# A change to a kernel

A Trainium2 kernel in raw Bass. Each change is traced through the code before it is run; then its result is given, and at the end why.

## The inputs

From the reference program:

~~~python
D_MODEL = 2048
BATCH = 1
SEQ = 256
DEPTH = 1
D_CONV = 512
N_CONV_GROUPS = 4
D_ATT = 1024
N_HEADS = 8
HEAD_DIM = 128
D_CFM = 512
N_CFM_GROUPS = 4
D_MIX = D_CONV + D_ATT + D_CFM
D_IN = 3 * D_CONV + 3 * D_ATT + 2 * D_CFM
SHORT_CONV_W = 3
CFM_CONV_W = 31
MOBA_BLOCK = 256
MOBA_TOPK = 3
Q_CHUNK = 64
N_GROUPS = 4
EXPERTS_PER_GROUP = 8
N_EXPERTS = N_GROUPS * EXPERTS_PER_GROUP
TOPK_IN_GROUP = 2
D_EXPERT = 512
ROW_BLOCK = 128
EPS = 1e-6
NEG = -1e30
kernel_name = 'hymba_parallel_conv_moba_conformer_hmoe'
_drawn_inputs = setup_inputs
def setup_inputs(seed: int = 0) -> dict:
    key = jax.random.key(seed)
    ks = jax.random.split(key, 20)
    L, D = DEPTH, D_MODEL
    def nrm(k, shape, scale):
        return jax.random.normal(k, shape, jnp.float32) * scale
    return {
        'x': nrm(ks[0], (BATCH, SEQ, D), 1.0),
        'norm1_g': 1.0 + nrm(ks[1], (L, D), 0.01),
        'w_in': nrm(ks[2], (L, D, D_IN), D ** -0.5),
        'conv_a_w': nrm(ks[3], (L, SHORT_CONV_W, D_CONV), SHORT_CONV_W ** -0.5),
        'conv_c_w': nrm(ks[4], (L, CFM_CONV_W, D_CFM), CFM_CONV_W ** -0.5),
        'conv_c_b': nrm(ks[5], (L, D_CFM), 0.01),
        'ln_c_g': 1.0 + nrm(ks[6], (L, D_CFM), 0.01),
        'ln_c_b': nrm(ks[7], (L, D_CFM), 0.01),
        'w_out': nrm(ks[8], (L, D_MIX, D), D_MIX ** -0.5),
        'norm2_g': 1.0 + nrm(ks[9], (L, D), 0.01),
        'router_g_w': nrm(ks[10], (L, D, N_GROUPS), D ** -0.5),
        'router_g_b': nrm(ks[11], (L, N_GROUPS), 0.01),
        'router_e_w': nrm(ks[12], (L, D, N_EXPERTS), D ** -0.5),
        'router_e_b': nrm(ks[13], (L, N_EXPERTS), 0.01),
        'w_gate': nrm(ks[14], (L, N_EXPERTS, D, D_EXPERT), D ** -0.5),
        'w_up': nrm(ks[15], (L, N_EXPERTS, D, D_EXPERT), D ** -0.5),
        'w_down': nrm(ks[16], (L, N_EXPERTS, D_EXPERT, D), D_EXPERT ** -0.5),
        'final_g': 1.0 + nrm(ks[17], (D,), 0.01),
    }
def setup_inputs(seed=0):
    import zlib
    import numpy as np
    out = dict(_drawn_inputs(seed))
    spreads = {}
    factors = {'norm1_g': 2.909,
     'conv_c_b': 3.441,
     'ln_c_g': 14.004,
     'ln_c_b': 49.054,
     'norm2_g': 3.218,
     'router_g_b': 8.883,
     'router_e_b': 19.693,
     'final_g': 180.779}
    for name, (base, spread) in spreads.items():
        noise = np.random.default_rng([zlib.crc32(name.encode()), seed]).standard_normal(out[name].shape)
        drawn = base * np.exp(spread * noise) if base else spread * noise
        out[name] = __import__('jax').numpy.asarray(drawn.astype(out[name].dtype))
    for name, factor in factors.items():
        out[name] = (out[name] * factor).astype(out[name].dtype)
    return out
~~~

## The kernel

This version passes the check below. Parts that the changes do not touch are left out, as marked.

~~~python
from contextlib import ExitStack
import concourse.bass as bass
from concourse import mybir
ALU = mybir.AluOpType
ACT = mybir.ActivationFunctionType
AX = mybir.AxisListType
F32 = mybir.dt.float32
F32R = mybir.dt.float32r
BF16 = mybir.dt.bfloat16
I32 = mybir.dt.int32
U32 = mybir.dt.uint32
P = 128
S = 256
T = S // P
D = 2048
C = D // P
NB = 512
J = NB // P
# ... lines 19 to 21 left out
GROUPS, PER_GROUP = 4, 8
# ... lines 23 to 29 stand in the diff
CM = C // STAGES
# ... lines 31 to 39 left out
QUARTERS = 4
BLOCKS = D // NB
# ... lines 42 to 51 left out
PIECE = C * NB // 2
# ... lines 53 to 58 left out
RETURNS = 2 * BLOCKS
# ... lines 60 to 65 left out
def hybrid_moe_program(nc, a, out):
    with ExitStack() as ctx:
        def sb(name, shape, dt=F32):
            return ctx.enter_context(nc.sbuf_tensor(name, shape, dt))
        def sem(name):
            return ctx.enter_context(nc.semaphore(name))
        x_tok = sb("x_tok", [P, T, D])
        with ExitStack() as early:
            bias_d = early.enter_context(nc.sbuf_tensor("bias_d", [P, 3 * P], F32))
# ... lines 75 to 87 stand in the diff
            w_hi = [early.enter_context(nc.sbuf_tensor(f"w_hi{i}", [P, CW], F32R)) for i in range(PARTS)]
            w_lo = [early.enter_context(nc.sbuf_tensor(f"w_lo{i}", [P, CW], F32R)) for i in range(PARTS)]
        ring = [sb(f"ring{k}", [P, PIECE]) for k in range(EARLY)]
# ... lines 91 to 102 left out
        def u3(at, a_, b_, pat="p (a b) -> p a b"):
# ... lines 104 to 115 left out
        sqT = u3(HC0, J, S)
# ... lines 117 to 128 stand in the diff
        y_rows = sb("y_rows", [P, HD])
# ... lines 130 to 132 left out
        before = sb("before", [P, P])
        g1 = sb("g1", [P, C])
# ... lines 135 to 141 stand in the diff
        gidx = sb("gidx", [P, T, GW], U32)
        eidx = sb("eidx", [P, T, GW], U32)
# ... lines 144 to 151 stand in the diff
        pos = sb("pos", [P, T, E])
        crowd_mask = sb("crowd_mask", [P, E])
        crowd_now = sb("crowd_now", [P, T, E])
# ... lines 155 to 176 stand in the diff
        def x_block(z, t, b):
# ... lines 178 to 183 left out
        bank = [ctx.enter_context(nc.psum_tensor(f"bank{i}", [P, NB], F32)) for i in range(8)]
# ... lines 185 to 212 left out
        index_ready = sem("index_ready")
        places_done = sem("places_done")
        sums_done = sem("sums_done")
        places_saved = sem("places_saved")
# ... lines 217 to 221 left out
        pool_step = sem("pool_step")
# ... lines 223 to 230 left out
        turned = sem("turned")
        short_tap = sem("short_tap")
        turned_dve = sem("turned_dve")
        turned_act = sem("turned_act")
# ... lines 235 to 247 left out
        y_act = sem("y_act")
# ... lines 249 to 269 left out
        tables_ready = sem("tables_ready")
# ... lines 271 to 276 left out
        win_ready = sem("win_ready")
# ... lines 278 to 282 left out
        y_dve = sem("y_dve")
# ... lines 284 to 287 left out
        scattered = sem("scattered")
# ... lines 289 to 308 left out
        SS, MS, RT_, RSTD = col(0, 2), col(2, 2), col(4, 2), col(6, 2)
# ... lines 310 to 312 left out
        SLOT = small[:, 48:52]
        KOV, NONE = small[:, 52:52 + OVER], small[:, 52 + OVER:52 + 2 * OVER]
        UPPER = slice(W_ROWS, 2 * W_ROWS)
# ... lines 316 to 325 left out
        def expert_pieces(e):
            gate, up, down = (a[n][0][bass.ds(e, 1)].rearrange("e (p x) n -> p (e x n)", p=P)
# ... lines 328 to 330 left out
        HALF = (slice(0, PART), slice(PART, PIECE))
# ... lines 332 to 341 left out
        def load(sp, b, chunks, first=0):
            for m, src in list(enumerate(chunks))[first:]:
                if not (isinstance(b, int) and b == 0):
                    sp.wait_ge(lo_made, chunk(4 * b + (m - 4)))
                dst = stage[m][:, :]
                if len(src.shape) == 3:
                    dst = dst.rearrange("p (c n) -> p c n", c=CM)
                sp.dma_start(dst, src).then_inc(w_loaded[m], 16)
        def split_hi(act, b, br, m):
# ... lines 351 to 353 left out
            nc.scalar.activation(w_hi[(br + m) % PARTS][:, :], stage[m][:, :], ACT.Copy).then_inc(hi_made, 1)
        def split_lo(dve, b, br, m):
            i = (br + m) % PARTS
            dve.wait_ge(hi_made, chunk(4 * b + m))
# ... lines 358 to 370 stand in the diff
        assert not {FINAL_SLOT, LEFT_SLOT, OUT_SLOT} & set(CROWD_SLOTS)
        IN_BANK, SECOND_BANK, FIRST_BACK = 0, 7, (1, 3, 6, 0)
        block = ctx.enter_context(nc.Block())
        @block.sync
        def _(sp):
# ... lines 376 to 404 left out
            first = expert_pieces(0)
# ... lines 406 to 436 left out
            def load_half(e, k, src, h):
                slot, part = slot_of(e, k), HALF[h]
# ... lines 439 to 459 left out
            sp.wait_ge(in_used, QUARTERS + 2)
# ... lines 461 to 468 stand in the diff
                    src = expert_pieces(e)
# ... lines 470 to 487 left out
            for half in range(2):
                for k in (down_first, down_last):
                    dst, piece = ring[slot_of(E - 1, k)][:, :], src[k]
                    dst, piece = (w.rearrange("p (x n) -> p x n", x=2)[:, :, half * HD:(half + 1) * HD] for w in (dst, piece))
                    sp.dma_start(dst, piece).then_inc(last_loaded[2 * half + k - down_first], 16)
            for k in range(PIECES):
                if slot_of(E - 2, k) == FINAL_SLOT:
                    wait_used(E - 2, k)
# ... lines 496 to 501 stand in the diff
                    sp.dma_start(ring[CROWD_SLOTS[k]][:, :], src).then_inc(crowd_loaded[k], 16)
# ... lines 503 to 525 left out
        def _(pool):
            step = [0]
            def link(ins):
                step[0] += 1
                ins.then_inc(pool_step, 1)
                pool.wait_ge(pool_step, step[0])
# ... lines 532 to 534 left out
            pool.affine_select(out=ident[:, :], in_=ident[:, :], compare_op=ALU.not_equal, fill=1.0,
                               base=0, pattern=[[-1, P]], channel_multiplier=1).then_inc(consts, 1)
            pool.iota(bias_d[:, 0:P], pattern=[[1, P]], base=0, channel_multiplier=-1,
                      allow_small_or_imprecise_dtypes=True)
            link(pool.iota(bias_d[:, P:3 * P], pattern=[[1, 2 * P]], base=-P, channel_multiplier=-1,
                           allow_small_or_imprecise_dtypes=True))
            pool.affine_select(out=bias_d[:, 0:P], in_=bias_d[:, 0:P], compare_op=ALU.is_ge, fill=MASKED,
                               base=0, pattern=[[-1, P]], channel_multiplier=1).then_inc(consts, 1)
            pool.affine_select(out=bias_d[:, P:3 * P], in_=bias_d[:, P:3 * P], compare_op=ALU.is_ge, fill=MASKED,
                               base=P, pattern=[[-1, 2 * P]], channel_multiplier=1).then_inc(consts, 1)
            link(pool.memset(before[:, :], 1.0))
            pool.affine_select(out=before[:, :], in_=before[:, :], compare_op=ALU.is_ge, fill=0.0,
                               base=-1, pattern=[[1, P]], channel_multiplier=-1).then_inc(consts, 1)
            pool.tensor_copy(ones_b[:, :], ones[:, :])
            pool.wait_ge(consts, 5)
            link(pool.tensor_copy(before_b[:, :], before[:, :]))
# ... lines 551 to 561 stand in the diff
            pool.memset(rbias[:, GROUPS:GW], MASKED)
            scale = g2r[:, :, :].rearrange("p b j -> p (b j)").unsqueeze(2)
            pool.tensor_tensor(rw[:, :, 0:GROUPS], rg.rearrange("p (c g) -> p c g", c=C),
                               scale.broadcast_to([P, C, GROUPS]), ALU.mult).then_inc(rw_ready, 1)
            pool.tensor_tensor(rw[:, :, GW:], re.rearrange("p (c g) -> p c g", c=C),
                               scale.broadcast_to([P, C, E]), ALU.mult).then_inc(rw_ready, 1)
# ... lines 568 to 573 left out
        def _(act):
            step = [0]
            def link(ins):
                step[0] += 1
                ins.then_inc(act_step, 1)
                act.wait_ge(act_step, step[0])
# ... lines 580 to 731 left out
            nc.scalar.activation(xT[:, 1, 0:NB // 2], bank[5][:, 0:NB // 2], ACT.Copy).then_inc(xT_half, 1)
# ... lines 733 to 738 left out
            nc.scalar.activation(Q2, DIFF, ACT.Exp).then_inc(gates_exp, 1)
# ... lines 740 to 747 stand in the diff
                nc.scalar.activation(silu_g[:, :], bank[at][0:W_ROWS, :], ACT.Silu,
                                     scale=root_row[0:W_ROWS, :]).then_inc(silu_done, 1)
            def turned_rows(t):
                act.wait_ge(gates_turned, t + 1)
                if not (isinstance(t, int) and t == 0):
                    act.wait_ge(scattered, RETURNS * t)
                nc.scalar.activation(gatesT[:, :], bank[4][:, 0:T * P], ACT.Copy).then_inc(gatesT_ready, 1)
                act.wait_ge(down_used, J * t + J)
                nc.scalar.activation(y_rows[:, 0:NB], bank[4][:, :], ACT.Copy).then_inc(y_act, 1)
            def expert_act(t, at=IN_BANK):
                silu_rows(t, at)
                window(t + 1)
                turned_rows(t)
            def sort_out(c):
                act.wait_ge(sorted_done, c + 1)
                nc.scalar.activation(x_sorted[:, c, :], bank[SORT_BANK[c % len(SORT_BANK)]][:, :], ACT.Copy,
                                     scale=g2[:, c:c + 1]).then_inc(sorted_act, 1)
            for c in range(1, C, 2):
# ... lines 766 to 781 stand in the diff
                                     accum_out=sq_final[:, h, n:n + 1]).then_inc(done, 1)
            def last_squares(half, order):
                for h, tile in order:
                    act.wait_ge(returned, RETURNS * (E - 1) + RETURNS // 2 + 4 * half + 2 * h + tile + 1)
# ... lines 786 to 790 left out
            for z in range(2):
                js = slice(2 * z, 2 * z + 2)
                nc.scalar.activation(silu_j[:, :, js], gate_j[:, :, js], ACT.Silu,
                                     scale=root_row[0:W_ROWS, :]).then_inc(silu_done if z else silu_half, 1)
            act.wait_ge(gates_turned, e + 1)
            act.wait_ge(scattered, RETURNS * e)
# ... lines 797 to 831 left out
        def _(dve):
            step = [0]
            def link(ins):
                step[0] += 1
                ins.then_inc(dve_step, 1)
                dve.wait_ge(dve_step, step[0])
# ... lines 838 to 934 left out
            def xv_out(m):
                if m == 1:
# ... lines 937 to 943 left out
                    for i in range(TAPS_A):
                        for j in range(J):
# ... lines 946 to 948 left out
                            else:
                                dve.wait_ge(short_tap, (i - 1) * J + j + 1)
                                ins = V.scalar_tensor_tensor(tmpT[:, j, :], zT[:, j, i:i + S], w, tmpT[:, j, :],
# ... lines 952 to 1065 left out
            def did(ins):
                route[0] += 1
                ins.then_inc(route_step, 1)
                return route[0]
            def after(n):
                dve.wait_ge(route_step, n)
            LAST = BLOCKS - 1
# ... lines 1073 to 1129 left out
            a1 = logits_of(1)
            after(a1)
            a1 = group_max(1)
            a0 = expert_index(0)
            after(a1)
            a1 = group_index(1)
            after(a1)
            a1 = other_group(1)
            mark_later(0)
            after(a1)
            a1 = mask_others(1)
            after(a1)
            a1 = expert_max(1)
            after(a1)
            a1 = expert_index(1)
# ... lines 1145 to 1151 left out
            V.tensor_tensor(DIFF, emax[:, :, 1], emax[:, :, 0], ALU.subtract).then_inc(gates_in, 1)
            after(chosen)
            for t in range(T):
                dve.wait_ge(places_done, t + 1)
                for k in range(2):
# ... lines 1157 to 1183 stand in the diff
                    V.tensor_scalar(of[:, t, 0:E], iota_row[:, 0:E], choice(t, 0), first, ALU.is_equal, ALU.mult)
                    n[t] = did(V.tensor_scalar(gate_part[:, t, :], iota_row[:, 0:E], choice(t, 1), second,
                                               ALU.is_equal, ALU.mult))
                for t in range(T):
                    after(n[t])
# ... lines 1189 to 1210 stand in the diff
                link(V.tensor_copy(over_i[:, OVER:2 * OVER], KOV[0:1, :]))
                V.engine_nop().then_inc(tables_ready, 1)
            def made_gates(t):
# ... lines 1214 to 1230 stand in the diff
                dve.wait_ge(root_made, t + 1)
                V.scalar_tensor_tensor(hidden[:, :], bank[at][UPPER, :], root_row[UPPER, :], silu_g[:, :], ALU.mult,
                                       ALU.mult).then_inc(hidden_ready, 1)
            def hidden_back(t):
                dve.wait_ge(hidden_turned, t + 1)
                V.tensor_copy(hiddenT[:, :], bank[2][:, 0:J * W_ROWS]).then_inc(hiddenT_ready, 1)
# ... lines 1237 to 1239 left out
            def upper_rows(t):
                dve.wait_ge(down_used, J * t + J)
                if not (isinstance(t, int) and t == 0):
                    dve.wait_ge(scattered, RETURNS * t)
# ... lines 1244 to 1251 stand in the diff
            a1 = did(V.tensor_tensor(SHARE2, SHARE2, GSUM, ALU.mult))
            after(a1)
            a1 = did(V.reciprocal(SHARE1, SHARE2))
            after(a1)
            a1 = did(V.tensor_tensor(SHARE1, SHARE1, RT_, ALU.mult))
            after(a1)
# ... lines 1258 to 1277 stand in the diff
                return_rows(e - 1, 0, BACK_BANK)
                hidden_rows(e)
                return_rows(e - 1, 1, BACK_BANK)
# ... lines 1281 to 1283 left out
            return_rows(0, 0, FIRST_BACK)
# ... lines 1285 to 1294 stand in the diff
                    n = 2 * half + tile
                    dve.wait_ge(scattered, RETURNS * (E - 1) + 4 * half + i + 1)
                    at = x_tok[:, h, n * NB:(n + 1) * NB]
                    V.scalar_tensor_tensor(at, bank[LAST_BANK[half][i]][:, :], gate_of[:, h, E - 1:E], at, ALU.mult,
                                           ALU.add).then_inc(returned, 1)
            def scale_left(t):
                dve.wait_ge(returned, RETURNS // 2 + RETURNS * (E - 1) + 2 * t + 2)
                V.tensor_tensor(left_scaled[:, t, :], x_tok[:, t, LEFT], final_w[:, LEFT], ALU.mult)
            def final_mean(t):
                dve.wait_ge(fin_squared, 2 * t + 6)
                link(V.tensor_reduce(SS[:, t:t + 1], sq_final[:, t, :], AX.X, ALU.add))
                V.tensor_scalar(MS[:, t:t + 1], SS[:, t:t + 1], 1.0 / D, EPS, ALU.mult, ALU.add).then_inc(fin_ms, 1)
# ... lines 1307 to 1313 left out
            e = E - 1
# ... lines 1315 to 1321 stand in the diff
            for z in range(2):
                js = slice(2 * z, 2 * z + 2)
# ... lines 1324 to 1327 left out
                V.scalar_tensor_tensor(hidden_j[:, :, js], up_j[:, :, js], root_row[UPPER, :], silu_j[:, :, js], ALU.mult,
                                       ALU.mult).then_inc(hidden_ready if z else hidden_half, 1)
            dve.wait_ge(turned_half, 1)
# ... lines 1331 to 1337 stand in the diff
            scale_left(1)
# ... lines 1339 to 1342 left out
            for lo in (HD, HD + NB):
                scaled_out(0, slice(lo, lo + NB)).then_inc(fin_ready, 1)
# ... lines 1345 to 1352 left out
            with dve.If(flag > 0):
                mask, now, kept = crowd_mask[:, :], crowd_now[:, :, :], crowd_kept[:, :]
                for i in range(OVER):
                    crowd_link(V.tensor_scalar(mask, ramp[:, :], KOV[:, i:i + 1], None, ALU.is_equal))
# ... lines 1357 to 1363 stand in the diff
                    crowd_link(V.tensor_reduce(root_of[:, :, E + i], now, AX.X, ALU.add))
                with dve.Fori(E, E + OVER) as t:
# ... lines 1366 to 1371 left out
                dve.wait_ge(crowd_squared, RETURNS)
                crowd_link(V.tensor_reduce(SS, sq_final[:, :, :], AX.X, ALU.add))
                V.tensor_scalar(MS, SS, 1.0 / D, EPS, ALU.mult, ALU.add).then_inc(crowd_ms, 1)
# ... lines 1375 to 1380 left out
        def _(pe):
            M = nc.tensor
# ... lines 1383 to 1537 left out
            def turn_tile(b, t):
                x_j = x_tok[:, t, b * NB:(b + 1) * NB].rearrange("p (k j) -> p j k", j=J)
                pe.wait_ge(mixed_added, T * b + t + 1)
                for j in range(J):
                    other = b == BLOCKS - 1 and t == T - 1 and j >= 2
# ... lines 1543 to 1579 left out
            score_tile(BLOCKS - 1, 1)
# ... lines 1581 to 1606 stand in the diff
                for t in range(T):
# ... lines 1608 to 1612 left out
            def sort(c):
                if c == GROUP:
                    pe.wait_ge(places_saved, T + 1)
# ... lines 1616 to 1621 left out
            def gate_up(t, q, gate, up, rows_of, into=IN_BANK, part=range(C // QUARTERS)):
# ... lines 1623 to 1630 stand in the diff
                pe.wait_ge(gates_made, T * t + T)
                if not (isinstance(t, int) and t == 0):
                    pe.wait_ge(y_act, t)
# ... lines 1634 to 1645 left out
            def down(t, first, last, arrived):
                pe.wait_ge(gatesT_ready, t + 1)
                pe.wait_ge(hiddenT_ready, t + 1)
                if not (isinstance(t, int) and t == 0):
                    pe.wait_ge(y_dve, t)
                for j in range(J):
                    arrived(j)
                    for n in range(2):
                        for upper in range(2):
                            at = (j % 2) * PART + (2 * upper + n) * NB
                            ins = M.matmul(bank[4 + n][upper * W_ROWS:(upper + 1) * W_ROWS, :],
# ... lines 1657 to 1673 stand in the diff
                slot, count = piece_at(e, k)
# ... lines 1675 to 1686 left out
            def first_expert(q):
# ... lines 1688 to 1692 left out
                    arrived_at(0, 1)
# ... lines 1694 to 1700 stand in the diff
            first_expert(0)
# ... lines 1702 to 1709 left out
            pe.wait_ge(win_ready, 1)
# ... lines 1711 to 1729 left out
            def expert(t, of, waits, arrived):
                pe.wait_ge(win_ready, t)
# ... lines 1732 to 1742 left out
                banks_free(t - 1, 1)
                scatter(t - 1, 1, BACK_BANK)
                turn_hidden(t)
# ... lines 1746 to 1765 stand in the diff
            last_quarter(e, 1)
# ... lines 1767 to 1791 left out
# ... lines 1792 to 1798 stand in the diff
            pe.wait_ge(win_ready, e)
            last_quarter(e, 0)
            back(e - 1, 0)
# ... lines 1802 to 1810 stand in the diff
            pe.wait_ge(hiddenT_half, 1)
# ... lines 1812 to 1822 left out
            with pe.If(flag > 0):
                with pe.Fori(E, E + OVER) as t:
                    pe.wait_ge(win_ready, t)
# ... lines 1826 to 1854 left out
~~~

## The check

Each version is built for the chip and then run in the instruction-level simulator with its race detector on. The run must end, and the outputs must be finite and agree with the reference within bounds. A version can fail by a data race, a semaphore race, a deadlock, NaN or inf, wrong values, a read of memory that it has not written, or a refusal by the build. The simulator fills memory that was never written with NaN and refuses most reads of bytes that still belong to an earlier tile.

## Change 1, to the kernel above

~~~diff
--- before.py
+++ after.py
@@ -23,7 +23,9 @@
 E = GROUPS * PER_GROUP
 SLOTS = 2 * S
 W_ROWS = 64
-OVER = SLOTS // W_ROWS - 1
+W_TILE = W_ROWS // T
+OVER = T * (2 * P // (W_TILE + 1))
+APART = 1024
 HD = D // 2
 EPS = 1e-6
 STAGES = 4
@@ -75,13 +77,14 @@
             rstdT = early.enter_context(nc.sbuf_tensor("rstdT", [P, S], F32))
             parT = early.enter_context(nc.sbuf_tensor("parT", [P, J, N_PAR], F32))
             rw = early.enter_context(nc.sbuf_tensor("rw", [P, C, RW], F32))
-        pick = sb("pick", [P, T, SLOTS], F32R)
-        starts = sb("starts", [P, E + OVER + 1])
-        counts = sb("counts", [P, E + OVER])
-        over = sb("over", [P, 4, E])
+        pick = sb("pick", [P, T, S], F32R)
+        starts = sb("starts", [P, T, E + OVER + 1])
+        over = sb("over", [P, 8, E])
         gate_part = sb("gate_part", [P, T, E])
         mine = sb("mine", [P, 2, T, E])
         root_of = sb("root_of", [P, T, E + OVER])
+        rank = sb("rank", [P, T, E + OVER])
+        hiddenT = sb("hiddenT", [P, J * W_ROWS])
         with ExitStack() as early:
             h_both = early.enter_context(nc.sbuf_tensor("h_both", [P, C * 2 * S], F32R))
             stage = [early.enter_context(nc.sbuf_tensor(f"stage{m}", [P, CW], F32)) for m in range(STAGES)]
@@ -117,12 +120,11 @@
         hcT, zT = u3(HC0, J, HCW), u3(Z0, J, ZC)
         xvT, bgT = u3(Q0, J, S), u3(K0, J, S)
         logits = u3(TMP0, HALF_HEADS, SOFT)
-        hiddenT = sb("hiddenT", [P, J * W_ROWS])
         gates_now = sb("gates_now", [P, T, P])
         gatesT = sb("gatesT", [P, T * P])
         rows_now = sb("rows_now", [P, NB])
         silu_g, hidden = rows_now[W_ROWS:, :], rows_now[0:W_ROWS, :]
-        sq_out = (pick[:, 0, :], rows_now[:, :])
+        sq_out = (pick[:, :, :].rearrange("p t n -> p (t n)"), rows_now[:, :])
         win_t = sb("win", [P, C * W_ROWS])
         win = win_t[:, :].rearrange("p (c n) -> p c n", c=C)
         xT = win_t[:, :].rearrange("p (t n) -> p t n", t=T)
@@ -135,7 +137,7 @@
         g2 = sb("g2", [P, C])
         g2r = sb("g2r", [P, BLOCKS, J])
         rbias = sb("rbias", [P, RW])
-        small = sb("small", [P, 72])
+        small = sb("small", [P, 52 + 2 * OVER])
         lg = sb("lg", [P, T, RW])
         gmax = sb("gmax", [P, T, GW])
         emax = sb("emax", [P, T, GW])
@@ -144,8 +146,7 @@
         gexp = sb("gexp", [P, T, GW])
         sq_parts = sb("sq_parts", [P, T, BLOCKS])
         index = sb("index", [P, T, 2, E + 1], BF16)
-        s33 = sb("s33", [P, E + 1])
-        rank = sb("rank", [P, T, E + OVER])
+        s33 = sb("s33", [P, T, E + 1])
         gate_of = sb("gate_of", [P, T, E + OVER])
         masked = sb("masked", [P, T, E])
         root_row = sb("root_row", [P, 24])[:, 0:1]
@@ -155,22 +156,24 @@
         crowd_kept = sb("crowd_kept", [P, T])
         sq_final = sb("sq_final", [P, T, D // NB])
         ramp = sb("ramp", [P, E])
-        iota_row = sb("iota_row", [P, SLOTS])
+        iota_slot = sb("iota_slot", [P, T, S])
+        iota_row = iota_slot[:, T - 1, :]
         grp_of = sb("grp_of", [P, E])
         ones_b = sb("ones_b", [P, P], BF16)
         before_b = sb("before_b", [P, P], BF16)
         from_b = sb("from_b", [P, P], BF16)
-        iota_win = sb("iota_win", [P, 2 * W_ROWS])
-        start_i = sb("start_i", [1, E + OVER + 1], I32)
+        iota_win = sb("iota_win", [P, T, 2 * W_ROWS])
+        start_i = sb("start_i", [1, T, E + OVER + 1], I32)
         over_i = sb("over_i", [1, 2 * OVER], I32)
         with ExitStack() as mixers:
+            mixers.enter_context(nc.sbuf_tensor("y_pad", [P, W_TILE], F32))
             y_hi, y_lo = (mixers.enter_context(nc.sbuf_tensor(n, [P, C * S], F32R)) for n in ("y_hi", "y_lo"))
         ring += [zone_u[:, k * PIECE:(k + 1) * PIECE] for k in range(RING - EARLY)]
         final_w = ring[FINAL_SLOT][:, 0:D]
-        sorted_rows = sb("sorted_rows", [P, (C + 1) * SLOTS])
-        x_sorted = sorted_rows[:, 0:C * SLOTS].rearrange("p (c n) -> p c n", c=C)
-        x_sorted_pad = sorted_rows[:, C * SLOTS:C * SLOTS + P]
-        lent_piece = sorted_rows[:, PIECE:2 * PIECE]
+        sorted_rows = sb("sorted_rows", [P, W_TILE + (C + 1) * SLOTS])
+        x_sorted = sorted_rows[:, W_TILE:W_TILE + C * SLOTS].rearrange("p (c n) -> p c n", c=C)
+        x_sorted_pads = (sorted_rows[:, 0:W_TILE], sorted_rows[:, W_TILE + C * SLOTS:2 * W_TILE + C * SLOTS])
+        lent_piece = sorted_rows[:, W_TILE + PIECE:W_TILE + 2 * PIECE]
         yT_hi, yT_lo = (z[:, :].rearrange("p (c s) -> p c s", c=C) for z in (y_hi, y_lo))
         def x_of(z, t, c):
             return x_split[:, z, t, c // CM, c % CM, :]
@@ -358,13 +361,15 @@
             nc.vector.tensor_tensor(w_lo[i][:, :], stage[m][:, :], w_hi[i][:, :].bitcast(F32),
                                     ALU.subtract).then_inc(lo_made, 1)
         def x_sorted_from(first):
-            return sorted_rows[:, bass.ds(first, C * SLOTS)].rearrange("p (c n) -> p c n", c=C)[:, :, 0:W_ROWS]
+            return sorted_rows[:, bass.ds(first, C * SLOTS)].rearrange("p (c n) -> p c n", c=C)[:, :, 0:W_TILE]
         SCORE_BANK, TURN_BANK, OUT_BANK = (6, 7, 0, 1), (2, 3, 6, 7), (4, 5, 0, 1)
         SORT_BANK, GROUP = (1, 3, 6, 2, 7, 5), 4
         MEAN_BANK, VAR_BANK, MIXED_BANK = 6, 2, (2, 0)
-        BACK_BANK, BACK_ORDER = (1, 3, 6, 7), (0, 2, 1, 3)
+        BACK_BANK, BACK_ORDER = (1, 3, 6, 7), tuple((h, upper) for upper in range(2) for h in range(T))
         LAST_BANK = (BACK_BANK, (0, 2, 4, 5))
         LAST_ORDER = tuple((h, tile) for h in range(T) for tile in range(2))
+        def rows_of_tile(h, upper):
+            return slice(upper * W_ROWS + h * W_TILE, upper * W_ROWS + (h + 1) * W_TILE)
         SQUARES_SLOT, LEFT_SLOT, OUT_SLOT = 0, 3, 4
         left_scaled, final_out = (ring[k][:, 0:T * n].rearrange("p (t n) -> p t n", t=T)
                                   for k, n in ((LEFT_SLOT, HD), (OUT_SLOT, D)))
@@ -461,8 +466,6 @@
             load_half(2, up_first, third, 1)
             load_half(2, gate_last, third, 1)
             load_next(2, down_last, slot_of(2, down_last), third)
-            sp.wait_ge(tables_ready, 1)
-            flag = sp.value_load(over_i[0:1, OVER:OVER + 1], min_val=0, max_val=E)
             with sp.Fori(1, ROUNDS) as i:
                 for r in range(ROUND):
                     e = i * ROUND + r
@@ -496,6 +499,8 @@
             assert FINAL_SLOT not in [slot_of(E - 1, k) for k in range(PIECES)]
             assert FINAL_SLOT in [slot_of(E - 2, k) for k in range(PIECES)] and FINAL_SLOT not in CROWD_SLOTS
             sp.dma_start(final_w, a["final_g"].rearrange("(o d) -> o d", o=1).broadcast_to([P, D])).then_inc(fg_loaded, 16)
+            sp.wait_ge(tables_ready, 1)
+            flag = sp.value_load(over_i[0:1, OVER:OVER + 1], min_val=0, max_val=E)
             def load_crowd(t, e):
                 sp.wait_ge(down_used, J * t)
                 for k, src in enumerate(expert_pieces(e)):
@@ -551,11 +556,14 @@
             pool.tensor_tensor(from_b[:, :], ones_b[:, :], before_b[:, :], ALU.subtract).then_inc(consts, 1)
             pool.iota(ramp[:, :], pattern=[[-1, E]], base=E, channel_multiplier=0,
                       allow_small_or_imprecise_dtypes=True).then_inc(consts, 1)
-            pool.iota(iota_win[:, :], pattern=[[0, 2], [1, W_ROWS]], base=0, channel_multiplier=0,
-                      allow_small_or_imprecise_dtypes=True)
+            for t in range(T):
+                pool.iota(iota_win[:, t, :], pattern=[[0, 2], [APART, T], [1 if t else -1, W_TILE]],
+                          base=-APART if t else W_TILE - 1, channel_multiplier=0, allow_small_or_imprecise_dtypes=True)
             pool.iota(grp_of[:, :], pattern=[[1, GROUPS], [0, PER_GROUP]], base=0, channel_multiplier=0,
                       allow_small_or_imprecise_dtypes=True).then_inc(consts, 1)
-            pool.iota(iota_row[:, :], pattern=[[1, SLOTS]], base=0, channel_multiplier=0,
+            pool.iota(iota_slot[:, 0, :], pattern=[[-1, S]], base=S - 1, channel_multiplier=0,
+                      allow_small_or_imprecise_dtypes=True)
+            pool.iota(iota_slot[:, 1, :], pattern=[[1, S]], base=0, channel_multiplier=0,
                       allow_small_or_imprecise_dtypes=True).then_inc(consts, 1)
             link(pool.memset(rw[:, :, GROUPS:GW], 0.0))
             pool.wait_ge(router_loaded, ROUTER_LOADS)
@@ -740,8 +748,10 @@
             act.wait_ge(router_loaded, ROUTER_LOADS)
             nc.scalar.activation(warm[:, :], warm[:, :], ACT.Silu)
             def window(t):
-                first = act.value_load(start_i[0:1, bass.ds(t, 1)], min_val=0, max_val=SLOTS)
-                nc.scalar.activation(win, x_sorted_from(first), ACT.Copy).then_inc(win_ready, 1)
+                for h in range(T):
+                    first = act.value_load(start_i[0:1, h, bass.ds(t, 1)], min_val=h * (S + W_TILE), max_val=S + h * (S + W_TILE))
+                    ins = nc.scalar.activation(win[:, :, h * W_TILE:(h + 1) * W_TILE], x_sorted_from(first), ACT.Copy)
+                ins.then_inc(win_ready, 1)
             def silu_rows(t, at=IN_BANK):
                 act.wait_ge(root_made, t + 1)
                 act.wait_ge(in_used, QUARTERS * t + QUARTERS)
@@ -766,16 +776,16 @@
                 sort_out(c)
             act.wait_ge(sorted_act, C // 2)
             act.wait_ge(sorted_dve, C // 2)
-            act.wait_ge(starts_ready, 1)
+            act.wait_ge(starts_ready, T)
             window(1)
             silu_rows(0)
             turned_rows(0)
             expert_act(1, SECOND_BANK)
             expert_act(2)
+            with act.Fori(3, E - 1) as e:
+                expert_act(e)
             act.wait_ge(tables_ready, 1)
             flag = act.value_load(over_i[0:1, OVER:OVER + 1], min_val=0, max_val=E)
-            with act.Fori(3, E - 1) as e:
-                expert_act(e)
             def final_square(half, h, tile, done):
                 n = 2 * half + tile
                 nc.scalar.activation(ring[SQUARES_SLOT][:, (BLOCKS * h + n) * NB:(BLOCKS * h + n + 1) * NB], x_tok[:, h, n * NB:(n + 1) * NB], ACT.Square,
@@ -1157,27 +1167,34 @@
                     n[t] = did(V.scalar_tensor_tensor(mine[:, k, t, :], iota_row[:, 0:E], choice(t, k), bank[4 + t][:, 0:E],
                                                       ALU.is_equal, ALU.mult, accum_out=SLOT[:, k * T + t:k * T + t + 1]))
                 after(n[t])
-                n[t] = did(V.tensor_scalar(pick[:, t, :], iota_row[:, :], SLOT[:, t:t + 1], None, ALU.is_equal))
+                n[t] = did(V.tensor_scalar(pick[:, t, :], iota_slot[:, t, :], SLOT[:, t:t + 1], None, ALU.is_equal))
                 after(n[t])
-                V.scalar_tensor_tensor(pick[:, t, :], iota_row[:, :], SLOT[:, T + t:T + t + 1],
+                V.scalar_tensor_tensor(pick[:, t, :], iota_slot[:, t, :], SLOT[:, T + t:T + t + 1],
                                        pick[:, t, :].bitcast(F32), ALU.is_equal, ALU.add).then_inc(pick_ready, 1)
             rows_lo(BLOCKS - 1, 1)
             dve.wait_ge(sums_done, 1)
-            V.tensor_copy(s33[:, :], bank[7][:, 0:E + 1]).then_inc(places_saved, 1)
+            V.tensor_copy(s33[:, :, :], bank[7][:, 0:T * W_ROWS].rearrange("p (t e) -> p t e", t=T)[:, :, 0:E + 1]).then_inc(places_saved, 1)
             for t in range(T):
                 V.tensor_copy(pos[:, t, :], bank[4 + t][:, 0:E]).then_inc(places_saved, 1)
             def sort_out(c):
                 dve.wait_ge(sorted_done, c + 1)
                 V.tensor_scalar(x_sorted[:, c, :], bank[SORT_BANK[c % len(SORT_BANK)]][:, :], g2[:, c:c + 1],
                                 None, ALU.mult).then_inc(sorted_dve, 1)
+            left, start, now = (over[:, T * i:T * i + T, :] for i in range(3))
+            mask, most = over[:, 3 * T, :], over[:, 3 * T + 1, :]
+            every = mask.unsqueeze(1).broadcast_to([P, T, E])
             dve.wait_ge(places_saved, T + 1)
-            V.memset(starts[:, E:], 0.0)
-            V.memset(x_sorted_pad, 0.0)
-            a1 = did(V.tensor_copy(starts[:, 0:E], s33[:, 0:E]))
-            V.tensor_tensor(counts[:, 0:E], s33[:, 1:E + 1], s33[:, 0:E], ALU.subtract)
-            after(a1)
-            V.tensor_copy(start_i[:, 0:E], starts[0:1, 0:E]).then_inc(starts_ready, 1)
             sort_out(0)
+            sort_out(2)
+            for pad in x_sorted_pads:
+                V.memset(pad, 0.0)
+            sort_out(4)
+            sort_out(6)
+            V.memset(starts[:, :, E:], 0.0)
+            V.tensor_scalar(start_i[:, 0, 0:E], s33[0:1, 0, 0:E], -1.0, float(S), ALU.mult, ALU.add).then_inc(starts_ready, 1)
+            V.tensor_scalar(start_i[:, 1, 0:E], s33[0:1, 1, 0:E], float(S + W_TILE), None, ALU.add).then_inc(starts_ready, 1)
+            V.tensor_copy(start[:, :, :], s33[:, :, 0:E])
+            V.tensor_tensor(left[:, :, :], s33[:, :, 1:E + 1], s33[:, :, 0:E], ALU.subtract)
             def by_choice(of, values):
                 for t in range(T):
                     first, second = values(t)
@@ -1189,22 +1206,21 @@
                     n[t] = did(V.tensor_tensor(of[:, t, 0:E], of[:, t, 0:E], gate_part[:, t, :], ALU.add))
                 after(n[T - 1])
             for t in range(T):
-                V.tensor_tensor(rank[:, t, 0:E], pos[:, t, :], s33[:, 0:E], ALU.subtract)
+                V.tensor_tensor(rank[:, t, 0:E], pos[:, t, :], s33[:, t, 0:E], ALU.subtract)
             by_choice(root_of, lambda t: (RSTD[:, t:t + 1], RSTD[:, t:t + 1]))
-            sort_out(2)
-            left, start, mask, now = (over[:, i, :] for i in range(4))
             def crowded(i):
-                link(V.scalar_tensor_tensor(mask, left, float(W_ROWS), ramp[:, :], ALU.is_gt, ALU.mult))
+                link(V.tensor_tensor(most, left[:, 0, :], left[:, 1, :], ALU.max))
+                link(V.scalar_tensor_tensor(mask, most, float(W_TILE), ramp[:, :], ALU.is_gt, ALU.mult))
                 link(V.tensor_reduce(KOV[:, i:i + 1], mask, AX.X, ALU.max))
                 link(V.tensor_scalar(mask, ramp[:, :], KOV[:, i:i + 1], None, ALU.is_equal))
-                V.scalar_tensor_tensor(start, mask, float(W_ROWS), start, ALU.mult, ALU.add)
-                link(V.scalar_tensor_tensor(left, mask, -float(W_ROWS), left, ALU.mult, ALU.add))
-                V.tensor_tensor(gate_part[:, 0, :], mask, start, ALU.mult)
-                link(V.tensor_tensor(now, mask, left, ALU.mult))
-                V.tensor_reduce(starts[:, E + i:E + i + 1], gate_part[:, 0, :], AX.X, ALU.add)
-                link(V.tensor_reduce(counts[:, E + i:E + i + 1], now, AX.X, ALU.add))
+                V.scalar_tensor_tensor(left, every, -float(W_TILE), left, ALU.mult, ALU.add)
+                link(V.scalar_tensor_tensor(start, every, float(W_TILE), start, ALU.mult, ALU.add))
+                link(V.tensor_tensor(now, every, start, ALU.mult))
+                link(V.tensor_reduce(starts[:, :, E + i], now, AX.X, ALU.add))
             def crowded_tables():
-                V.tensor_copy(start_i[:, E:], starts[0:1, E:])
+                V.tensor_scalar(start_i[:, 1, E:], starts[0:1, 1, E:], float(S), float(S + W_TILE), ALU.min, ALU.add)
+                link(V.tensor_scalar(now[0:1, 0, 0:OVER + 1], starts[0:1, 0, E:], -1.0, -float(S), ALU.mult, ALU.max))
+                V.tensor_scalar(start_i[:, 0, E:], now[0:1, 0, 0:OVER + 1], float(S), None, ALU.add)
                 link(V.tensor_scalar(NONE, KOV, -1.0, float(E), ALU.mult, ALU.add))
                 link(V.tensor_scalar(NONE, NONE, float(E - 1), None, ALU.min))
                 link(V.tensor_copy(over_i[:, 0:OVER], NONE[0:1, :]))
@@ -1214,17 +1230,17 @@
                 if not (isinstance(t, int) and t == 0):
                     dve.wait_ge(gates_turned, t)
                 for h in range(T):
-                    V.tensor_scalar(gates_now[:, h, :], iota_win[:, :], rank[:, h, bass.ds(t, 1)], root_of[:, h, bass.ds(t, 1)],
+                    V.tensor_scalar(gates_now[:, h, :], iota_win[:, h, :], rank[:, h, bass.ds(t, 1)], root_of[:, h, bass.ds(t, 1)],
                                     ALU.is_equal, ALU.mult).then_inc(gates_made, 1)
             def made_roots(t):
                 dve.wait_ge(gates_turned, t + 1)
                 V.tensor_reduce(root_row[:, :], bank[4][:, 0:T * P], AX.X, ALU.add).then_inc(root_made, 1)
-            def return_rows(t, h, banks, part=range(4)):
-                for i in part:
-                    n = BACK_ORDER[i]
-                    dve.wait_ge(scattered, RETURNS * t + (4 * h + i + 1))
+            def return_rows(t, p, banks):
+                for i, (h, upper) in enumerate(BACK_ORDER):
+                    n = p + 2 * upper
+                    dve.wait_ge(scattered, RETURNS * t + (4 * p + i + 1))
                     at = x_tok[:, h, n * NB:(n + 1) * NB]
-                    V.scalar_tensor_tensor(at, bank[banks[n]][:, :], gate_of[:, h, bass.ds(t, 1)], at, ALU.mult,
+                    V.scalar_tensor_tensor(at, bank[banks[i]][:, :], gate_of[:, h, bass.ds(t, 1)], at, ALU.mult,
                                            ALU.add).then_inc(returned, 1)
             def hidden_made(t, at=IN_BANK):
                 dve.wait_ge(silu_done, t + 1)
@@ -1244,8 +1260,6 @@
                 V.tensor_copy(y_rows[:, NB:HD], bank[5][:, :]).then_inc(y_dve, 1)
             dve.sem_inc(returned, RETURNS // 2)
             made_gates(0)
-            sort_out(4)
-            sort_out(6)
             dve.wait_ge(gates_exp, T + 1)
             a1 = did(V.tensor_scalar(SHARE2, Q2, 1.0, None, ALU.add))
             after(a1)
@@ -1258,20 +1272,17 @@
             a1 = did(V.tensor_tensor(SHARE2, SHARE1, Q2, ALU.mult))
             after(a1)
             by_choice(gate_of, lambda t: (SHARE1[:, t:t + 1], SHARE2[:, t:t + 1]))
-            V.tensor_copy(left, counts[:, 0:E])
-            link(V.tensor_copy(start, starts[:, 0:E]))
-            for i in range(2):
-                crowded(i)
             made_roots(0)
             for c in range(8, C, 2):
                 sort_out(c)
-            for i in range(2, 5):
+            for i in range(3):
                 crowded(i)
             hidden_rows(0)
-            for i in range(5, OVER):
+            for i in range(3, 5):
                 crowded(i)
             upper_rows(0)
-            crowded_tables()
+            for i in range(5, 8):
+                crowded(i)
             def expert_dve(e):
                 made_gates(e)
                 made_roots(e)
@@ -1285,10 +1296,15 @@
             hidden_rows(1, SECOND_BANK)
             return_rows(0, 1, FIRST_BACK)
             upper_rows(1)
+            for i in range(8, 11):
+                crowded(i)
             expert_dve(2)
-            flag = dve.value_load(over_i[0:1, OVER:OVER + 1], min_val=0, max_val=E)
+            for i in range(11, OVER):
+                crowded(i)
+            crowded_tables()
             with dve.Fori(3, E - 1) as e:
                 expert_dve(e)
+            flag = dve.value_load(over_i[0:1, OVER:OVER + 1], min_val=0, max_val=E)
             def last_returns(half, part=range(4)):
                 for i in part:
                     h, tile = LAST_ORDER[i]
@@ -1315,7 +1331,7 @@
             made_gates(e)
             return_rows(e - 1, 0, BACK_BANK)
             made_roots(e)
-            return_rows(e - 1, 1, BACK_BANK, range(0, 2))
+            return_rows(e - 1, 1, BACK_BANK)
             dve.wait_ge(root_made, e + 1)
             hidden_j, up_j, silu_j = (r.rearrange("p (k j) -> p k j", j=J)
                                       for r in (hidden[:, :], bank[IN_BANK][UPPER, :], silu_g[:, :]))
@@ -1331,7 +1347,6 @@
             V.tensor_copy(hiddenT[:, 0:2 * W_ROWS], bank[2][:, 0:2 * W_ROWS]).then_inc(hiddenT_half, 1)
             dve.wait_ge(hidden_turned, e + 1)
             V.tensor_copy(hiddenT[:, 2 * W_ROWS:], bank[5][:, 0:2 * W_ROWS]).then_inc(hiddenT_ready, 1)
-            return_rows(e - 1, 1, BACK_BANK, range(2, 4))
             last_returns(0)
             dve.wait_ge(fg_loaded, 16)
             scale_left(0)
@@ -1357,7 +1372,7 @@
                     every = mask.unsqueeze(1).broadcast_to([P, T, E])
                     crowd_link(V.tensor_tensor(now, pos[:, :, :], every, ALU.mult))
                     crowd_link(V.tensor_reduce(kept, now, AX.X, ALU.add))
-                    V.tensor_scalar(rank[:, :, E + i], kept, starts[:, E + i:E + i + 1], None, ALU.subtract)
+                    V.tensor_tensor(rank[:, :, E + i], kept, starts[:, :, E + i], ALU.subtract)
                     crowd_link(V.tensor_tensor(now, gate_of[:, :, 0:E], every, ALU.mult))
                     crowd_link(V.tensor_reduce(gate_of[:, :, E + i], now, AX.X, ALU.add))
                     crowd_link(V.tensor_tensor(now, root_of[:, :, 0:E], every, ALU.mult))
@@ -1581,26 +1596,24 @@
             pe.wait_ge(consts, ROUTE_CONSTS)
             for i in range(KEEP_ROUTE):
                 M.matmul(bank[0][:, 0:P], ones_b[:, :], before_b[:, :], start=True, stop=True)
-            pe.wait_ge(index_ready, T)
             for t in range(T):
+                pe.wait_ge(index_ready, t + 1)
                 dst = bank[4 + t][:, 0:E]
                 for k in range(2):
                     M.matmul(dst, before_b[:, :], index[:, t, k, 1:], start=(k == 0), stop=False)
-                    M.matmul(dst, from_b[:, :], index[:, t, k, 0:E], start=False, stop=False)
-                    other = index[:, 1, k, 0:E] if t == 0 else index[:, 0, k, 1:]
-                    ins = M.matmul(dst, ones_b[:, :], other, start=False, stop=(k == 1))
+                    ins = M.matmul(dst, from_b[:, :], index[:, t, k, 0:E], start=False, stop=(k == 1))
                 ins.then_inc(places_done, 1)
             for t in range(T):
                 for k in range(2):
-                    ins = M.matmul(bank[7][:, 0:E + 1], ones_b[:, :], index[:, t, k, :], start=(t == 0 and k == 0),
-                                   stop=(t == T - 1 and k == 1))
+                    ins = M.matmul(bank[7][:, t * W_ROWS:t * W_ROWS + E + 1], ones_b[:, :], index[:, t, k, :], start=(k == 0),
+                                   stop=(k == 1))
             ins.then_inc(sums_done, 1)
             for i in range(KEEP_PICK):
                 M.matmul(bank[0][:, 0:P], ones_b[:, :], before_b[:, :], start=True, stop=True)
             def sort_part(c, t, z):
                 last = t == T - 1 and z == 1
-                ins = M.matmul(bank[SORT_BANK[c % len(SORT_BANK)]][:, :], x_of(z, t, c), pick[:, t, :],
-                               start=(t == 0 and z == 0), stop=last)
+                ins = M.matmul(bank[SORT_BANK[c % len(SORT_BANK)]][:, t * S:(t + 1) * S], x_of(z, t, c), pick[:, t, :],
+                               start=(z == 0), stop=(z == 1))
                 if last:
                     ins.then_inc(sorted_done, 1)
             def first_group():
@@ -1623,8 +1636,8 @@
                 half, dst = (q % 2) * PART, bank[into]
                 for i in part:
                     c, at = q * (C // QUARTERS) + i, slice(half + i * NB, half + (i + 1) * NB)
-                    M.matmul(dst[0:W_ROWS, :], rows_of[:, c, 0:W_ROWS], gate[:, at], start=(c == 0), stop=(c == C - 1))
-                    ins = M.matmul(dst[UPPER, :], rows_of[:, c, 0:W_ROWS], up[:, at], start=(c == 0), stop=(c == C - 1))
+                    M.matmul(dst[0:W_ROWS, :], rows_of[:, c], gate[:, at], start=(c == 0), stop=(c == C - 1))
+                    ins = M.matmul(dst[UPPER, :], rows_of[:, c], up[:, at], start=(c == 0), stop=(c == C - 1))
                 if part[-1] == C // QUARTERS - 1:
                     ins.then_inc(in_used, 1)
             def turn_gates(t):
@@ -1657,17 +1670,15 @@
                                            hiddenT[:, j * W_ROWS:(j + 1) * W_ROWS], (last if j >= 2 else first)[:, at:at + NB],
                                            start=(j == 0), stop=(j == J - 1))
                     ins.then_inc(down_used, 1)
-            def scatter(t, h, banks, part=range(4)):
+            def scatter(t, p, banks):
                 pe.wait_ge(gatesT_ready, t + 1)
-                pe.wait_ge(y_act, t + 1)
-                pe.wait_ge(y_dve, t + 1)
-                for n in (BACK_ORDER[i] for i in part):
-                    rows_at = UPPER if n >= 2 else slice(0, W_ROWS)
-                    at = (n % 2) * NB
-                    M.matmul(bank[banks[n]][:, :], gatesT[rows_at, h * P:(h + 1) * P], y_rows[rows_at, at:at + NB],
+                pe.wait_ge(y_dve if p else y_act, t + 1)
+                for at_bank, (h, upper) in zip(banks, BACK_ORDER):
+                    rows_at = rows_of_tile(h, upper)
+                    M.matmul(bank[at_bank][:, :], gatesT[rows_at, h * P:(h + 1) * P], y_rows[rows_at, p * NB:(p + 1) * NB],
                              start=True, stop=True).then_inc(scattered, 1)
-            def banks_free(t, h):
-                pe.wait_ge(returned, RETURNS * t + (4 * h + RETURNS // 2))
+            def banks_free(t, p):
+                pe.wait_ge(returned, RETURNS * t + (4 * p + RETURNS // 2))
             def piece(e, k):
                 return ring[slot_of(e, k)]
             def arrived_at(e, k, more=0):
@@ -1694,7 +1705,8 @@
                 if q == 2:
                     arrived_at(0, 2)
                     arrived_at(0, 3)
-                gate_up(0, q, lent_piece if q < 2 else piece(0, 2), piece(0, q // 2 * 2 + 1), x_sorted)
+                gate_up(0, q, lent_piece if q < 2 else piece(0, 2), piece(0, q // 2 * 2 + 1),
+                        x_sorted[:, :, S - W_TILE:S + W_TILE])
             first_group()
             for c in range(GROUP, HC):
                 sort(c)
@@ -1746,20 +1758,20 @@
                 down(t, piece(of, 4), piece(of, 5), arrived)
             for e in range(2, ROUND):
                 expert(e, e, arrived_in(e), arrived_down(e))
-            pe.wait_ge(tables_ready, 1)
-            flag = pe.value_load(over_i[0:1, OVER:OVER + 1], min_val=0, max_val=E)
             assert ROUND * PIECES % RING == 0 and len(TURN) == RING
             per_round = 16 * ROUND * PIECES // RING
             with pe.Fori(1, ROUNDS) as i:
                 for r in range(ROUND):
                     of, more = ROUND + r, i * per_round - per_round
                     expert(i * ROUND + r, of, arrived_in(of, more), arrived_down(of, more))
+            pe.wait_ge(tables_ready, 1)
+            flag = pe.value_load(over_i[0:1, OVER:OVER + 1], min_val=0, max_val=E)
             def last_quarter(e, q):
                 pe.wait_ge(last_in[e - (E - 2)][q], 2 * 16)
                 gate_up(e, q, piece(e, q // 2 * 2), piece(e, q // 2 * 2 + 1), win)
-            def back(e, h, part=range(4)):
-                banks_free(e, h)
-                scatter(e, h, BACK_BANK, part)
+            def back(e, p):
+                banks_free(e, p)
+                scatter(e, p, BACK_BANK)
             e = E - 2
             pe.wait_ge(win_ready, e)
             last_quarter(e, 0)
@@ -1792,7 +1804,7 @@
             def last_scatter(half):
                 pe.wait_ge(y_dve if half else y_act, E)
                 for i, (h, tile) in enumerate(LAST_ORDER):
-                    rows_at = UPPER if tile else slice(0, W_ROWS)
+                    rows_at = rows_of_tile(h, tile)
                     M.matmul(bank[LAST_BANK[half][i]][:, :], gatesT[rows_at, h * P:(h + 1) * P],
                              y_rows[rows_at, half * NB:(half + 1) * NB], start=True, stop=True).then_inc(scattered, 1)
             e = E - 1
@@ -1802,9 +1814,8 @@
             last_quarter(e, 1)
             turn_gates(e)
             last_quarter(e, 2)
-            back(e - 1, 1, range(0, 2))
+            back(e - 1, 1)
             last_quarter(e, 3)
-            back(e - 1, 1, range(2, 4))
             last_turn(0)
             last_turn(1)
             pe.wait_ge(gatesT_ready, E)
~~~

### Trace

1. Hunks in order.
   - Constants: OVER 7 → T*(256//33) = 14, W_TILE = 32, APART = 1024.
   - Allocation: pick [P,2,256]; starts, s33, iota_win and start_i gain a tile dimension; over has 8 rows; counts is gone; hiddenT and rank move; `y_pad` is added; sorted_rows is W_TILE + 17*512 wide.
   - BACK_ORDER and rows_of_tile; SP, ACT and PE move their `tables_ready` waits later.
   - Pool iotas; ACT window in two halves, `starts_ready` T.
   - DVE: pick, s33, start_i, crowded, return_rows, sort_out order, last returns.
   - PE: places per tile, sums in bank 7, sort_part halves, scatter with K = 32, last expert.

2. Space, in floats per partition: pick -512, starts +54, counts -39, over +128, root_of, rank and gate_of +14 each, small +8, s33 +33, iota_win +128, start_i +54, over_i +14, sorted_rows +32. The sum is -58, so the total falls. OVER = 14 also bounds the need: an extra window takes at least 33 of the 256 choices in a tile, so 7 per tile.

3. Aliasing of sorted_rows. y_pad takes 0..31, y_hi 32..4127, y_lo 4128..8223. PIECE is 4096, so `lent_piece` is 4128..8223, exactly y_lo, as before. Front pad 0..31 lies on y_pad, which nothing uses; the end pad 8224..8255 lies past y_lo.
   sq_out[0] now covers both pick tiles. Does pick[:,1] overwrite squares too early? The loop over t writes pick[:,0] first on the same VectorE queue, and pick[:,0] already shared those bytes, so tile 1 comes later still.

4. Slot geometry. iota_slot[:,0] is 255-n and iota_slot[:,1] is n. Tile 0, start s: slots s..s+31 are x_sorted columns 224-s..255-s, hence sorted_rows column 32+224-s = 256-s. The table writes `-1.0, float(S)`, which is 256-s. Tile 1: 32+256+s = 288+s, the table's S+W_TILE.
   Within tile 0's window column k holds rank 31-k; iota_win[:,0] has base 31, step -1: match. Tile 1 has base -1024, so its h=1 block is 0..31. The foreign blocks sit 1024 away and no rank reaches them.
   Limits: first is 0..256 and 288..544; 544 + 8192 = 8736 = 32 + 8704, the tensor's width. At s=256 chunk 15 reads 8224..8255, the pad; chunk 0 of tile 0 reads 0..31, the other pad. Both are memset before `starts_ready` is raised on the same queue (strict FIFO by the Trainium skill's page on PSUM), and ACT waits for T. Neighbouring chunks read by overhang are finite, and their gates are 0.
   Expert 0 uses columns 224..287: tile 0 reversed, tile 1 forward, the same layout as win.

5. Places. PE now waits `index_ready, t + 1`. Could bank 4 be written while VectorE still reads it? VectorE's copy from bank 4 into `xT` comes before `mark_later(0)` on its queue, and that instruction's increment of index_ready covers it; that closes it. The index_ready increments themselves are left out; the total T fits one per tile.
   Matmuls: before_b with index 1:, from_b with index 0:E, start on k=0, stop on k=1: the position within the tile, 0..255. The cross-tile term is dropped consistently.

6. Sums in bank 7: columns 0..32 for t=0, 64..96 for t=1. The start at t=1 clears the whole bank's bits, as the Trainium skill's PSUM page says, but group 0 is finished and its data stay. The copy takes 0:33 of each half, so no unwritten column is read.

7. sort_part puts tile t in half a bank with start on z=0. If z ran outside t, the second start would clear the first half's bits before its lo part, and hi would be lost. first_group shows `for t in range(T)` outermost, so t0's two parts end before t1 starts. The inner order of `sort` is left out; `last = t == T - 1 and z == 1` fits t outside z.

8. DVE order: sort_out(0), (2), (4), (6) now precede the tables. Does PE need something later from VectorE first? sort(4) waits `places_saved, T + 1`, incremented already. c=6 reuses bank 1 (six banks), which sort_out(0) has emptied. No circle in the printed lines.

9. crowded(i): left = over[0:2], start = over[2:4], now = over[4:6], mask row 6, most row 7: disjoint. most and mask are linked; left and start read `every` and write different rows; the linked start update also follows left. now is linked, starts[:,:,E+i] is linked. Calls cover 0-2, 3-4, 5-7, 8-10, 11-13: 14. KOV = 0 gives an empty mask because ramp is 32..1. start can pass 256 in the lighter tile; `ALU.min` and `ALU.max` clip only the load address, and no member is left there. Later rebinding of mask, now and every happens after the last call while building.

10. Scatter and return. BACK_ORDER = (0,0),(1,0),(0,1),(1,1). Scatter zips banks with it; return uses banks[i] and n = p+2*upper. Down writes bank 4+n at (2*upper+n)*NB, and y_rows[:, p*NB] upper half is block 2*upper+p: match. Rows: 0:32, 32:64, 64:96, 96:128, agreeing with gates_now's 64-row copies split by tile.
    Is K=32 from partition 96 legal? The Trainium skill's TensorE page allows tile starts 0/32/64/96 and measures four K=32 row tiles. Different row tiles must not share a bank; each of the four has its own, and reuse waits on returned.
    p=0 waits only y_act: it reads y_rows[:, 0:512], ACT's half. p=1 waits y_dve for 512:1024. Bank 5 is rewritten by down, which waits `y_dve, t`. ACT and VectorE overwrite only after scattered 8t.
    Counts: initial 4; banks_free(1,1) asks 8+4+4 = 16 = 4 + 8 + 4 returns. Consistent.

11. Last expert. VectorE: made_gates, return(30,0), made_roots, return(30,1), hidden. PE: q0, back(30,0), q1, turn_gates, q2, back(30,1), q3. back(30,1) asks returned 240+8, met after return(30,0). made_roots needs turn_gates, which needs only earlier gates. No cycle. last_scatter's rows_of_tile(h, tile) follows the same row split.

12. tables_ready: VectorE raises it before its Fori; the others wait after theirs. VectorE's earlier crowded calls depend on none of those waits. start_i columns from E on are read only in the crowd part, behind the flag.

13. Forecast: nothing found fails. The riskiest new access is the window overhang at sorted_rows 0 and 8224, closed by the two pad memsets ahead of starts_ready. What remains are the left-out inner loop of sort and the left-out index_ready increments. A pass is expected.

Verdict before the run: it passes the check (chance of passing: 82 in 100).

### Result

The version passed the check.

## Why change 1 passed

A near version failed with a data race:

~~~text
RaceCondition: Single-core race (core 0)
WRITE(h_both) without proper synchronization with prior op WRITE(rw) which is Pool instruction #25, but this WRITE is only synchronized with Pool instructions through #18.
Prior Instruction I-537 :  PL Memset out=[dt.float32@rw_set+4:[[640, 128], [40, 16], [1, 4]]] mode=Const constant=0  update:S[pool_step]++1
Current Instruction I-569 : ACT Activation wait:S[turned]>=1 out=[dt.float32r@h_both_set:[[8192, 128], [1, 256]]] in=[dt.float32@bank4_set:[[512, 128], [1, 256]], 0, dt.float32@g1_set:[[16, 128], [1, 1]], 0] func=ActivationFunctionType.Copy  update:S[turned_act]++1
~~~

From that version to this one:

~~~diff
--- before.py
+++ after.py
@@ -84,4 +84,6 @@
         mine = sb("mine", [P, 2, T, E])
         root_of = sb("root_of", [P, T, E + OVER])
+        rank = sb("rank", [P, T, E + OVER])
+        hiddenT = sb("hiddenT", [P, J * W_ROWS])
         with ExitStack() as early:
             h_both = early.enter_context(nc.sbuf_tensor("h_both", [P, C * 2 * S], F32R))
@@ -119,5 +121,4 @@
         xvT, bgT = u3(Q0, J, S), u3(K0, J, S)
         logits = u3(TMP0, HALF_HEADS, SOFT)
-        hiddenT = sb("hiddenT", [P, J * W_ROWS])
         gates_now = sb("gates_now", [P, T, P])
         gatesT = sb("gatesT", [P, T * P])
@@ -147,5 +148,4 @@
         index = sb("index", [P, T, 2, E + 1], BF16)
         s33 = sb("s33", [P, T, E + 1])
-        rank = sb("rank", [P, T, E + OVER])
         gate_of = sb("gate_of", [P, T, E + OVER])
         masked = sb("masked", [P, T, E])
~~~

The easiest place to break was address reuse. `bias_d`, `rstdT`, `parT` and `rw` belong to a closed `early` stack, so the tensors allocated next lie over them, and `h_both` starts where those tensors end. That stack allocation is inferred from the code and the message.

In floats per partition, `pick` through `root_of` came to 1501 before the change. With `pick` halved and `counts` gone they come to 1146. The closed stack reaches 1280 + 4·`N_PAR`, and `rw` is its last 640 floats (the message's row). So at 1146 `h_both` overlaps `rw` whatever `N_PAR` is.

This matches the near version's message. ACT's write to `h_both` waits only `turned`, which orders it after Pool instructions through #18. Pool's memset of `rw[:, :, GROUPS:GW]` is #25.

Placing `rank` (92) and `hiddenT` (256) ahead of `h_both` moves its start to 1494. `N_PAR` is left out. The reference's 3 + 31 + 3 channel parameters suggest 37, which ends `rw` at 1428; any value to 53 fits, alignment aside. `rank` and `hiddenT` are written only after routing, when `rw` has been used.

The deciding rule comes from the code and the message: different names on the same bytes still need an ordering wait between two engines when one of them writes. Whether a chip would corrupt the near version is not run.

The trace in hindsight. The forecast was right. Steps 4 and 9 to 11 carried the pass; their window addresses, 14 crowded calls and `returned` counts recount correctly. Step 11's "which needs only earlier gates" is too narrow: the printed `turn_gates` also waits `y_act, t`. ACT raises that after the previous expert's `down`, which PE issues earlier, so the conclusion of no cycle stands.

Step 2 has one false reason: "an extra window takes at least 33 of the 256 choices". Two extra windows of one expert need only 65 choices. The bound of 7 per tile still holds, since k extra windows need at least 32k + 1 choices.

Its sum of -58 is correct but is a total over all tensors. No step asked where `h_both` starts once `pick` shrinks, and the near version broke exactly there. Step 1 noted that `hiddenT` and `rank` move, without a purpose.

Steps 5 and 7 rested partly on left-out lines; the pass settles those doubts for the simulator.

To carry over. When a change shrinks or moves tensors allocated over a closed stack's bytes, recompute where the next tensor starts, and check that its first writer is ordered after every writer and reader of the old names it now covers.
